# A change to a kernel

A Trainium2 kernel in raw Bass. Each change is traced through the code before it is run; then its result is given, and at the end why.

## The inputs

From the reference program:

~~~python
D_MODEL = 1024
BATCH = 1
SEQ = 1024
DEPTH = 1
DEC_BATCH = 8
DEC_SEQ = 1
PAST_LEN = 8192
PAGE_SIZE = 128
GDN_HEAD_DIM = 128
GDN_WIDTH = D_MODEL // 2
GDN_HEADS = GDN_WIDTH // GDN_HEAD_DIM
GDN_CHUNK = 64
CONV_WIDTH = 4
S5_CH_PER_GROUP = 16
S5_WIDTH = D_MODEL - GDN_WIDTH
S5_GROUPS = S5_WIDTH // S5_CH_PER_GROUP
S5_STATE = 64
MIX_WIDTH = GDN_WIDTH + S5_WIDTH
QKV_WIDTH = 3 * GDN_WIDTH
IN_COLS = QKV_WIDTH + GDN_WIDTH + 2 * GDN_HEADS + S5_WIDTH
N_EXPERTS = 16
N_EXPERT_GROUPS = 4
EXPERTS_PER_GROUP = N_EXPERTS // N_EXPERT_GROUPS
TOP_K = 2
D_EXPERT = 256
NORM_EPS = 1e-6
kernel_name = 'hymba_gdn_s5_grouped_moe_step'
~~~

The reference program's inputs, by name, type and shape:

~~~text
x_prompt: float32 [1, 1024, 1024]
x_sample: float32 [8, 1, 1024]
c_prompt: float32 [1, 1024]
c_sample: float32 [8, 1024]
state_conv: float32 [1, 8, 3, 1536]
state_gdn: float32 [1, 8, 4, 128, 128]
state_s5_re: float32 [1, 8, 32, 64]
state_s5_im: float32 [1, 8, 32, 64]
norm1_g: float32 [1, 1024]
norm2_g: float32 [1, 1024]
w_ada: float32 [1, 1024, 6144]
b_ada: float32 [1, 6144]
w_in: float32 [1, 1024, 2568]
conv_w: float32 [1, 4, 1536]
a_log: float32 [1, 4]
dt_bias: float32 [1, 4]
gdn_norm_g: float32 [1, 128]
s5_lambda_re: float32 [1, 32, 64]
s5_lambda_im: float32 [1, 32, 64]
s5_log_dt: float32 [1, 32]
s5_b_re: float32 [1, 32, 64, 16]
s5_b_im: float32 [1, 32, 64, 16]
s5_c_re: float32 [1, 32, 16, 64]
s5_c_im: float32 [1, 32, 16, 64]
s5_d: float32 [1, 512]
s5_glu_w: float32 [1, 512, 512]
s5_glu_b: float32 [1, 512]
s5_norm_g: float32 [1, 512]
w_out: float32 [1, 1024, 1024]
w_router: float32 [1024, 16]
b_router: float32 [16]
w_gate: float32 [1, 16, 1024, 256]
w_up: float32 [1, 16, 1024, 256]
w_down: float32 [1, 16, 256, 1024]
final_g: float32 [1024]
~~~

## The kernel

This version passes the check below. Parts that the changes do not touch are left out, as marked.

~~~python
from contextlib import ExitStack
import concourse.bass as bass
from concourse import mybir
ALU = mybir.AluOpType
ACT = mybir.ActivationFunctionType
AX = mybir.AxisListType
F32 = mybir.dt.float32
I32 = mybir.dt.int32
U32 = mybir.dt.uint32
P = 128
D = 1024
KD = D // P
SEQ = 1024
NT = SEQ // P
DEC = 8
T = SEQ + DEC
HEADS = 4
GW = 512
# ... lines 19 to 22 left out
CH = 16
ST = 64
LAGS = 8
NCH = SEQ // LAGS
# ... lines 27 to 34 left out
    def did(self, ins, name=None):
        ins.then_inc(self.sem, 1)
        self.n += 1
        if name is not None:
            self.at[name] = self.n
# ... lines 40 to 44 left out
def emit(nc, A, O, marks):
    ctx = ExitStack()
    def sem(name):
        return ctx.enter_context(nc.semaphore(name))
    def steps(name):
        return Steps(sem(name), marks.setdefault(name, {}))
    def dram(name, shape, dt=F32):
        return nc.dram_tensor(name, shape, dt, kind="Internal").ap()
    with ctx:
        sb = lambda name, shape, dt=F32: ctx.enter_context(nc.sbuf_tensor(name, shape, dt))
        ps = [ctx.enter_context(nc.psum_tensor(f"bank{i}", [P, 512], F32)) for i in range(8)]
# ... lines 56 to 62 stand in the diff
        B_ADA, N1G, N2G, CONVW, GNG, SNG = 0, 48, 56, 64, 112, 113
        def bc(ap, shape, axis=2):
            return ap.unsqueeze(axis).to_broadcast(shape)
        def room(flat):
            at = [0]
            def part(rows, *shape):
                size = 1
                for n in shape:
                    size *= n
                v = flat[0:rows, at[0]:at[0] + size]
                at[0] += size
                assert at[0] <= flat.shape[1]
                if len(shape) == 2:
                    v = v.rearrange("p (a b) -> p a b", b=shape[1])
                elif len(shape) == 3:
                    v = v.rearrange("p (a b c) -> p a b c", b=shape[1], c=shape[2])
                return v
            return part
        mid = ctx.enter_context(ExitStack())
        msb = lambda name, shape, dt=F32: mid.enter_context(nc.sbuf_tensor(name, shape, dt))
        V = msb("V", [P, GROUPS, LAGS, CH])
        Vd_room = msb("Vd", [P, GW])
        Vd = Vd_room[0:DEC, :]
        NG = 8
# ... lines 87 to 96 left out
        s5 = {n: A["s5_" + n][0] for n in ("lambda_re", "lambda_im", "log_dt", "b_re", "b_im", "c_re", "c_im", "d")}
        ROUND = 12582912.0
        mid2 = ctx.enter_context(ExitStack())
        msb = lambda name, shape, dt=F32: mid2.enter_context(nc.sbuf_tensor(name, shape, dt))
        ZO = msb("ZO", [P, 18, GW])
        Z, Og = ZO[:, 0:9, :], ZO[:, 9:18, :]
        X = ZO[:, :, :].rearrange("p i n -> p (i n)").rearrange("p (i d) -> p i d", d=D)
        gates = msb("gates", [P, 9, 8])
        qkvT = msb("qkvT", [P, MQ, T])
# ... lines 106 to 109 left out
        HB, BL = NT * HEADS, 32
# ... lines 111 to 115 left out
        l_d, t_d, tt_d = (dram(n, (HB * 4, BL * BL)) for n in ("l_d", "t_d", "tt_d"))
        l_out, l_in, t_out, t_in = sem("l_out"), sem("l_in"), sem("t_out"), sem("t_in")
        def heads(ap):
            return ap.rearrange("p (h n) -> p h n", h=HEADS)
        def Lh(c):
            return heads(Og[:, c, :])
# ... lines 122 to 128 stand in the diff
        crow_room = s2.enter_context(nc.sbuf_tensor("crow_room", [P, QKV], F32))
        crows, sqT = crow_room[0:3 * DEC, :], crow_room[:, 0:T]
        newrows = crows[0:11, :]
        scratch = room(Og[:, :, :].rearrange("p i n -> p (i n)"))
        lamrow = scratch(GROUPS, 2, P)
        drow = scratch(GROUPS, CH)
        lr, li, dtl = (scratch(P, GROUPS) for _ in range(3))
        B1, wt = scratch(P, GROUPS, CH), scratch(P, GROUPS, CH)
# ... lines 137 to 139 left out
        gate_rows = scratch(P, T)
        assert gate_rows.shape[1] == T
# ... lines 142 to 144 left out
        P8 = pick8 = small[:, 48:56]
        zu_part = [crow1.rearrange("p q n -> p (q n)"), crow_room[:, 0:512]]
        preflat = pre[:, :, :].rearrange("p b t -> p (b t)")
        R_ = [heads(preflat[:, 0:512]), heads(preflat[:, 1536:2048])]
        D0 = preflat[:, 512:1536].rearrange("p (b h n) -> p b h n", b=2, h=HEADS)
        Lx = preflat[:, 0:1024].rearrange("p (i j) -> p i j", j=BL)
        Tx = preflat[:, 1024:2048].rearrange("p (i j) -> p i j", j=BL)
        s5_land, s5_x0, s5_c, hp_land = sem("s5_land"), sem("s5_x0"), sem("s5_c"), sem("hp_land")
        w_in_v = A["w_in"][0].rearrange("(k p) n -> p k n", p=P)
        BIG = 1e30
        w_cols = [0, 512, 1024, QKV, QKV + GW + 8]
        w_land, w_first = [sem("w_in_a"), sem("w_in_b")], sem("w_first")
        cland, vland = sem("c_land"), sem("vec_land")
# ... lines 158 to 166 stand in the diff
        vflat = V[:, :, :, :].rearrange("p g j c -> p (g j c)")
        w_ada = A["w_ada"][0].rearrange("(k p) n -> p k n", p=P)
        def ada_in(h, k):
            flat, at = (qflat, k) if h == 0 else (vflat, k) if k < 4 else (qflat, k + 4)
            return flat[:, at * D:(at + 1) * D].rearrange("p (n c) -> p n c", n=2)
        rows = [(A["b_ada"][0], 48), (A["norm1_g"][0], 8), (A["norm2_g"][0], 8),
                (A["conv_w"][0].rearrange("i n -> (i n)"), 48), (A["gdn_norm_g"][0], 1),
                (A["s5_norm_g"][0], 4)]
        zland = sem("zland")
        NE = NG * (NCH + 1)
# ... lines 177 to 184 left out
        SLOTS = 2 * T // P + EXPERTS
        ys_d = dram("ys_d", ((SLOTS + 4) * P, D))
        gate_land, conv_land, conv_out = sem("gate_land"), sem("conv_land"), sem("conv_out")
        pe, act, dve, pool = steps("s2_pe"), steps("s2_act"), steps("s2_dve"), steps("s2_pool")
        with nc.Block() as block:
            @block.sync
            def _(sp):
                def load_ada(h):
# ... lines 193 to 200 stand in the diff
                            sp.dma_start(X[:, i, :], A["x_prompt"][0, i * P:(i + 1) * P, :]).then_inc(x_land[n], 16)
                        else:
                            sp.dma_start(X[0:DEC, NT, :], A["x_sample"].rearrange("b o d -> (b o) d")).then_inc(x_land[n], 16)
                load_ada(0)
                sp.dma_start(w_ring[:, 0, :, 0:256], w_in_v[:, :, 0:256]).then_inc(w_first, 16)
                load_ada(1)
                sp.dma_start(crows[:, :], A["state_conv"][0].rearrange("b i n -> (b i) n")).then_inc(conv_land, 16)
                sp.dma_start(w_ring[:, 0, :, 256:512], w_in_v[:, :, 256:512]).then_inc(w_land[0], 16)
                with nc.allow_non_contiguous_dma(reason="eight gate columns"):
                    pool.wait(sp, "w_gates")
                    sp.dma_start(w_gates[:, :, 0:8], w_in_v[:, :, QKV + GW:QKV + GW + 8]).then_inc(gate_land, 16)
                def s5_constants():
                    sp.dma_start(hp[:, 0, :], A["dt_bias"][0:1, :].to_broadcast([P, HEADS])).then_inc(hp_land, 16)
                    sp.dma_start(hp[:, 1, :], A["a_log"][0:1, :].to_broadcast([P, HEADS])).then_inc(hp_land, 16)
# ... lines 215 to 218 left out
                    sp.dma_start(drow[:, :], s5["d"].rearrange("(g c) -> g c", c=CH)).then_inc(s5_land, 16)
                    b_re, b_im = (s5[n].rearrange("g p c -> p g c") for n in ("b_re", "b_im"))
                    for dst, src in ((B1[0:ST], b_re), (B1[ST:P], b_im), (B2[0:ST], b_im), (B2[ST:P], b_re)):
                        sp.dma_start(dst, src).then_inc(s5_land, 16)
                    c_re, c_im = (s5[n].rearrange("(q g) c p -> (g c) q p", q=4) for n in ("c_re", "c_im"))
                    for dst, src in ((crow1[:, :, 0:ST], c_re), (crow1[:, :, ST:P], c_im), (crow2[:, :, 0:ST], c_im), (crow2[:, :, ST:P], c_re)):
                        sp.dma_start(dst, src).then_inc(s5_c, 16)
                    for n, name in enumerate(("state_s5_re", "state_s5_im")):
                        sp.dma_start(x0row[:, :, n * ST:(n + 1) * ST], A[name][0].rearrange("(x b) g p -> (b g) x p", x=2)).then_inc(s5_x0, 16)
# ... lines 228 to 232 left out
                for q in range(1, 5):
                    pe.wait(sp, f"chunk{q - 2}" if q >= 2 else "adaT1")
                    sp.dma_start(w_ring[:, q % 2], w_in_v[:, :, w_cols[q]:w_cols[q] + 512]).then_inc(w_land[q % 2], 16)
# ... lines 236 to 246 left out
                l_v = l_d.rearrange("(b c h) (i j) -> b c i h j", b=4, h=HEADS, i=BL)
                for c in range(NT):
                    dve.wait(sp, f"L{c}")
                    for b in range(4):
                        rows_ = slice(b * BL, (b + 1) * BL)
                        sp.dma_start(l_v[b, c], Lh(c)[rows_, :, rows_]).then_inc(l_out, 16)
                sp.wait_ge(l_out, 16 * 4 * NT)
                sp.dma_start(Lx, l_d.rearrange("p (i j) -> p i j", i=BL)).then_inc(l_in, 16)
# ... lines 255 to 257 left out
                sp.dma_start(O["conv_s"][0, :, 0:2, :], A["state_conv"][0, :, 1:3, :]).then_inc(conv_out, 16)
                sp.wait_ge(conv_out, 48)
                dve.wait(sp, "T")
                sp.dma_start(t_d.rearrange("p (i j) -> p i j", i=BL), Tx).then_inc(t_out, 16)
                dve.wait(sp, "TT")
                sp.dma_start(tt_d.rearrange("p (i j) -> p i j", i=BL), Lx).then_inc(t_out, 16)
            @block.tensor
            def _(t):
                pool.wait(t, "ident")
# ... lines 267 to 273 stand in the diff
                for i in range(9):
                    n = P if i < NT else DEC
                    dve.wait(t, f"xs{i}")
                    for half_ in range(2):
# ... lines 278 to 280 left out
                        for k in range(4):
                            mm = t.transpose(ps[b][:, k * P:k * P + n], X[0:n, i, (4 * half_ + k) * P:(4 * half_ + k + 1) * P], ident[0:n, 0:n])
                        pe.did(mm, f"xT{half_}_{i}")
                def ada(h):
# ... lines 285 to 289 left out
                    for k in range(KD):
                        if k % 2 == 0:
                            t.wait_ge(ada_land[h][k // 2], 32)
                        for n in range(2):
                            j = 32 * (2 * n + k % 2)
                            mm = t.matmul(ps[6][j:j + 32, :], cP[:, k, :], ada_in(h, k)[:, n, :], start=(k < 2), stop=(k >= KD - 2))
                    pe.did(mm, f"ada{h}")
                def ada_turn(h):
# ... lines 298 to 302 left out
                    dve.wait(t, f"ada_row{h}")
# ... lines 304 to 317 left out
                def modulated(h):
                    dve.wait(t, f"hT{h}")
                    act.wait(t, f"hT{h}")
# ... lines 321 to 373 left out
                for step in range(2):
                    q = 3 + step
                    t.wait_ge(w_land[q % 2], 16 * (q // 2 + 1))
                    for i in range(9):
# ... lines 378 to 400 left out
                        if b == 1:
                            dve.wait(t, "crow")
# ... lines 403 to 413 left out
                        if 4 <= b < 8:
                            for m in (2 * (b - 4), 2 * (b - 4) + 1):
                                act.wait(t, f"sq{m}")
# ... lines 417 to 429 left out
                        if 8 <= b < 12:
                            for c in (2 * (b - 8), 2 * (b - 8) + 1):
                                if c >= 2:
                                    dve.wait(t, f"R{c - 2}")
# ... lines 434 to 452 left out
            @block.scalar
            def _(a):
                at = 0
                for v, n in rows:
# ... lines 457 to 469 stand in the diff
                def evict(i):
                    n = P if i < NT else DEC
                    pe.wait(a, f"xT0_{i}")
                    act.did(a.activation(hT[:, 0:4, i * P:i * P + n], ps[i % 3][:, :].rearrange("p (k n) -> p k n", k=4)[:, :, 0:n], ACT.Copy), f"ev0_{i}")
# ... lines 474 to 483 left out
                for h in range(2):
# ... lines 485 to 489 left out
                    for k in (4 * h + 1, 4 * h + 3):
                        act.did(a.activation(hT[:, k, 0:SEQ], hT[:, k, 0:SEQ], ACT.Identity, scale=A1[:, k, 0:1], bias=modT[:, k, 0:1]), f"hT{h}")
# ... lines 492 to 579 left out
            def _(g):
# ... lines 581 to 646 left out
                for c in range(NT):
                    dve.wait(g, f"R{c}")
# ... lines 649 to 661 left out
            def _(v):
# ... lines 663 to 669 left out
                def inverse_rms(lo, hi, name):
                    act.wait(v, f"ss{hi - 1}")
# ... lines 672 to 732 left out
                    dve.did(v.tensor_scalar(crow2[:, :, :], crow2[:, :, :], -1.0, None, ALU.mult), "crow")
# ... lines 734 to 865 left out
                pe.wait(v, "ss")
# ... lines 867 to 902 left out
                for i in range(BL - 1):
                    rows, cols = BL - 1 - i, i + 1
                    part = sub[:, 0:rows * cols].rearrange("p (i j) -> p i j", j=cols)
                    dve.drain(v)
                    dve.did(v.tensor_tensor(part, bc(Lx[:, i + 1:BL, i], [P, rows, cols]), bc(Tx[:, i, 0:cols], [P, rows, cols], 1), ALU.mult))
                    dve.drain(v)
                    dve.did(v.tensor_tensor(Tx[:, i + 1:BL, 0:cols], Tx[:, i + 1:BL, 0:cols], part, ALU.subtract), "T")
                dve.drain(v)
                dve.did(v.tensor_copy(Lx, Tx.rearrange("p i j -> p j i")), "TT")
# ... lines 912 to 924 stand in the diff
        ids_d = dram("ids_d", (BLOCKS * P, 1), I32)
        ids_zero, ids_clear = s3.enter_context(nc.sbuf_tensor("ids_zero", [P, BLOCKS], I32)), sem("ids_clear")
        s_out, s_in_land = sem("gdn_out"), sem("gdn_state_in")
# ... lines 928 to 952 stand in the diff
        def at_t(c):
            return hT[:, 0:HEADS, c * P:(c + 1) * P]
        def kd_t(c):
            return hT[:, HEADS:2 * HEADS, c * P:(c + 1) * P]
        with nc.Block() as block:
            @block.sync
            def _(sp):
                sp.wait_ge(t_out, 32)
                for dst, src in ((Yd, tt_d), (Xd, t_d)):
                    for b in range(4):
                        rows = slice(b * BL, (b + 1) * BL)
                        sp.dma_start(dst[rows], src[b * HB:(b + 1) * HB].rearrange("c (i j) -> i c j", i=BL)).then_inc(t_in, 16)
                pool.wait(sp, "no_ids")
                sp.dma_start(ids_d.rearrange("(p b) o -> p (b o)", p=P), ids_zero[:, :]).then_inc(ids_clear, 16)
                for b in range(DEC):
                    sp.dma_start(Sd[:, b], A["state_gdn"][0, b].rearrange("h k v -> k h v")).then_inc(s_in_land, 16)
                dve.wait(sp, f"Sd{HEADS - 1}_1")
                for b in range(DEC):
                    sp.dma_start(O["gdn_s"][0, b].rearrange("h k v -> k h v"), Sd[:, b]).then_inc(s_out, 16)
# ... lines 972 to 976 left out
            def _(g):
# ... lines 978 to 991 left out
                for c in range(NT):
                    act.wait(g, f"egb{c}")
# ... lines 994 to 1012 left out
                pool.did(g.tensor_tensor(ud, ud, vdb, ALU.add), "ud")
# ... lines 1014 to 1035 left out
            def _(t):
# ... lines 1037 to 1054 left out
                for c in range(1, NT):
                    if c >= 2:
                        dve.wait(t, f"R{c - 2}")
                        act.wait(t, f"egb{c - 2}")
# ... lines 1059 to 1070 left out
                def abc_qk():
                    pool.wait(t, "qk_prod")
                    dve.wait(t, "a8")
# ... lines 1074 to 1083 left out
                def decode_outer(h, half_):
                    pool.wait(t, f"Um{h}_{half_}")
                    if h or half_:
                        dve.wait(t, f"Sd{h}_0" if half_ else f"Sd{h - 1}_1")
# ... lines 1088 to 1110 left out
                def merge(c, step):
# ... lines 1112 to 1122 left out
                    elif step == 2:
                        dve.wait(t, f"dX1_{c}")
                        pool.wait(t, f"diag{c}")
# ... lines 1126 to 1148 left out
                for c in range(NT):
                    b = c % 2
                    for l in range(2):
                        if c > 0:
                            dve.wait(t, f"S{c - 1}_{l}")
                        else:
                            pool.wait(t, "XS")
                            act.wait(t, "rows")
                            dve.wait(t, f"R{NT - 1}")
                            act.wait(t, f"egb{NT - 1}")
# ... lines 1159 to 1199 left out
            def _(a):
                for c in range(NT):
                    b = c % 2
                    dve.wait(a, f"R{c}")
# ... lines 1204 to 1279 left out
            def _(v):
# ... lines 1281 to 1290 left out
                dve.did(v.tensor_tensor(a8, bc(ad, [DEC, HEADS, DEC]), bc(ident[0:DEC, 0:DEC], [DEC, HEADS, DEC], 1), ALU.mult), "a8")
                decay(0)
                for c in range(NT):
                    b = c % 2
                    act.wait(v, f"egb{c}")
# ... lines 1296 to 1303 left out
                pe.wait(v, "abc")
                dve.did(v.tensor_copy(abc, ps[3][:, 0:32].rearrange("p (h b) -> p h b", h=HEADS)))
                dve.did(v.tensor_tensor(qkr, ps[3][0:DEC, 64:96:8], rqk, ALU.mult), "qkr")
                def decode_add(h, half_):
                    pe.wait(v, f"outer{h}_{half_}")
                    pool.wait(v, f"Sd{h}")
# ... lines 1310 to 1324 left out
                def merge1(c):
                    b = c % 2
                    pe.wait(v, f"dY1_{c}")
                    pool.wait(v, f"diag{c}")
# ... lines 1329 to 1369 left out
                        merge2(c + 1)
                mean_square(NT - 1)
                gated_norm(NT - 1)
        s3.close()
# ... lines 1374 to 1381 stand in the diff
        X1 = t4("X1", [P, DEC, GROUPS])
        Ec2, Es2 = t4("Ec", [P, 2, NG, NCH + 1]), t4("Es", [P, 2, NG, NCH + 1])
        W = t4("W", [P, NG, LAGS, CH])
# ... lines 1385 to 1402 stand in the diff
        e_land = [sem("e_land0"), sem("e_land1")]
        def load_phases(sp, q):
# ... lines 1405 to 1411 stand in the diff
        tt_land, s5_out = sem("tt_land"), sem("s5_out")
        pe, act, dve, pool = steps("s4_pe"), steps("s4_act"), steps("s4_dve"), steps("s4_pool")
        with nc.Block() as block:
            @block.sync
            def _(sp):
# ... lines 1417 to 1422 left out
                for q in range(4):
# ... lines 1424 to 1428 left out
                    for j in range(LAGS):
                        sp.dma_start(TT[j * CH:(j + 1) * CH, :, j:LAGS, :], Kt[:, :, 0:LAGS - j, :]).then_inc(tt_land, 16)
# ... lines 1431 to 1442 left out
            def _(g):
# ... lines 1444 to 1453 left out
                for q in range(4):
                    gs, Es = slice(q * NG, (q + 1) * NG), Es2[:, q % 2]
                    for bnk in range(2):
                        dve.wait(g, f"rot{q}_{bnk}")
# ... lines 1458 to 1460 left out
            def _(t):
# ... lines 1462 to 1480 left out
                def turn_ada(q):
                    act.wait(t, f"ada_row{q}")
# ... lines 1483 to 1489 left out
                for q in range(4):
# ... lines 1491 to 1500 left out
                    for x in range(NG):
                        mm = t.matmul(ps[4 + x // 4][0:CH, (x % 4) * P:(x % 4 + 1) * P], Bb[:, gs[x], :],
                                      CL[:, x, 0:LAGS, :].rearrange("p k c -> p (k c)"), start=True, stop=True)
                    pe.did(mm, f"K{q}")
                    act.wait(t, f"U{q}")
                    for x in range(NG):
                        if x % 4 == 0:
                            act.wait(t, f"BM{q}_{x // 4}")
                        t.matmul(ps[x // 4][:, (x % 4) * P:(x % 4 + 1) * P], BM[:, x, :], U[:, x, :], start=True, stop=True)
                        mm = t.matmul(ps[2 + x // 4][:, (x % 4) * P:(x % 4 + 1) * P], BS[:, x, :], U[:, x, :], start=True, stop=True)
# ... lines 1511 to 1520 left out
                    for x in range(NG):
                        mm = t.matmul(ps[7][:, x * DEC:(x + 1) * DEC], BM[:, x, :], Ud[:, x, 1, :], start=False, stop=(x == NG - 1), skip_group_check=True)
                    pe.did(mm, f"x1_{q}")
                    if q > 0:
                        act.wait(t, f"yp{q - 1}")
                    dve.wait(t, f"K{q}")
# ... lines 1527 to 1536 stand in the diff
                    if q < 3:
                        turn_inputs(q + 1)
                    act.wait(t, f"ada_row{q}")
                    dve.wait(t, f"zc{q}")
                    dve.wait(t, f"K{q}")
                    t.wait_ge(tt_land, 16 * LAGS * (q + 1))
                    for x in range(NG):
                        dst = ps[4 + x // 4][:, (x % 4) * P:(x % 4 + 1) * P]
                        t.matmul(dst, U[:, x, :], TT[:, x].rearrange("p j c -> p (j c)"), start=True, stop=False)
                        t.matmul(dst, Zc[:, x, :], CL[:, x, 1:LAGS + 1, :].rearrange("p k c -> p (k c)"), start=False, stop=False)
                        mm = t.matmul(dst, Zs[:, x, :], CS[:, x].rearrange("p k c -> p (k c)"), start=False, stop=True)
                    pe.did(mm, f"yp{q}")
                    for x in range(NG):
                        dst = ps[6][0:DEC, x * CH:(x + 1) * CH]
                        t.matmul(dst, Ud[:, x, 0, :], TT[:, x, 0, :], start=True, stop=False)
# ... lines 1552 to 1560 left out
                pe.did(mm, "states")
            @block.scalar
            def _(a):
                for q in range(4):
                    pe.wait(a, f"U{q}")
# ... lines 1566 to 1572 stand in the diff
                        pe.wait(a, f"x1_{q - 1}")
                    for bnk in range(2):
                        src = ps[bnk][:, :].rearrange("p (g n) -> p g n", g=4)
                        part = slice(4 * bnk, 4 * bnk + 4)
                        act.did(a.activation(BM[:, part, :], src, ACT.Copy))
                        act.did(a.activation(BS[:, part, 0:ST], src[:, :, ST:P], ACT.Copy))
                        act.did(a.activation(BS[:, part, ST:P], src[:, :, 0:ST], ACT.Copy, scale=-1.0), f"BM{q}_{bnk}")
                    pe.wait(a, f"x1_{q}")
                    act.did(a.activation(X1[:, :, q * NG:(q + 1) * NG].rearrange("p b g -> p g b"),
                                         ps[7][:, 0:NG * DEC].rearrange("p (g b) -> p g b", g=NG), ACT.Copy), f"x1_{q}")
                    if q > 0:
                        pe.wait(a, f"adaT{q - 1}")
                    for c in range(2):
                        pe.wait(a, f"ada{2 * q + c}")
                        act.did(a.activation(ada_row[:, c * 512:(c + 1) * 512], ps[4 + c][:, :], ACT.Copy), f"ada_row{q}")
                    pe.wait(a, f"yp{q}")
                    for bnk in range(2):
                        c0 = (q * NG + 4 * bnk) * CH
                        for x in range(4):
                            act.did(a.activation(Yt[:, 0:LAGS, c0 + x * CH:c0 + (x + 1) * CH],
                                                 ps[4 + bnk][:, x * P:(x + 1) * P].rearrange("p (j c) -> p j c", j=LAGS), ACT.Gelu_apprx_tanh), f"yp{q}")
                    pe.wait(a, f"y{q}")
                    act.did(a.activation(Yt[0:DEC, LAGS, q * P:(q + 1) * P], ps[6][0:DEC, 0:P], ACT.Gelu_apprx_tanh), f"yd{q}")
# ... lines 1596 to 1599 left out
            def _(v):
# ... lines 1601 to 1604 left out
                def decode_inputs(q):
                    if q > 0:
                        pe.wait(v, f"U{q - 1}")
# ... lines 1608 to 1610 left out
                def tables(q):
# ... lines 1612 to 1619 left out
                    if q > 0:
                        pe.wait(v, f"BM{q - 1}")
# ... lines 1622 to 1633 left out
                for q in range(4):
                    gs, Ec, Es = slice(q * NG, (q + 1) * NG), Ec2[:, q % 2], Es2[:, q % 2]
                    pe.wait(v, f"K{q}")
                    if q > 0:
                        v.wait_ge(tt_land, 16 * LAGS * q)
# ... lines 1639 to 1648 left out
                    for bnk in range(2):
                        part = slice(4 * bnk, 4 * bnk + 4)
                        src, turned = (ps[x + bnk][:, :].rearrange("p (g n) -> p g n", g=4) for x in (0, 2))
                        tt(zin[:, part], src, Ec[:, part, 1:NCH + 1], ALU.mult)
                        tt(z2[:, part], turned, Es[:, part, 1:NCH + 1], ALU.mult, f"rot{q}_{bnk}")
                    if q == 0:
                        pool.wait(v, "clear")
                    for x in range(NG):
                        pool.wait(v, f"zin{q}_{x // 4}")
                        dve.did(v.tensor_tensor_scan(zs[:, x, 1:NCH + 1], rho[:, q * NG + x:q * NG + x + 1].to_broadcast([P, NCH]),
                                                     zin[:, x, :], 0.0, ALU.mult, ALU.add), f"scan{q}")
                    if q > 0:
                        pe.wait(v, f"y{q - 1}")
                    tt(Zc[:, :, :], zs[:, :, 0:NCH], Ec[:, :, 0:NCH], ALU.mult)
                    dve.did(v.tensor_tensor(Zs[:, :, :], zs[:, :, 0:NCH], Es[:, :, 0:NCH], ALU.mult))
                    for n, tab in enumerate((Ec, Es)):
                        dve.did(v.tensor_tensor(zl[:, n, gs], zs[:, :, NCH], tab[:, :, NCH], ALU.mult), f"zc{q}")
# ... lines 1666 to 1671 left out
                                                bc(vecT[:, B_ADA + m0:B_ADA + m0 + 8], [P, 8, 9]), ALU.add), f"mod{n}")
        s4a.close()
        X2 = sb("X2", [P, 9, D])
        combine = sb("combine", [P, 9, 2])
# ... lines 1676 to 1682 stand in the diff
        t6 = lambda name, shape, dt=F32: s6.enter_context(nc.sbuf_tensor(name, shape, dt))
        H2 = t6("H2", [P, 9, D])
        h2_flat = H2[:, :, :].rearrange("p i d -> p (i d)")
        gsq, glu_b = h2_flat[:, 0:GW], h2_flat[:, D:D + GW]
        glu_w = h2_flat[:, 2 * D:2 * D + 4 * GW].rearrange("p (k n) -> p k n", k=4)
        G = h2_flat[:, 9 * D - 9 * GW:9 * D].rearrange("p (i n) -> p i n", i=9)
        g_land = sem("glu_land")
        gpe, gact, gdve = steps("s5_pe"), steps("s5_act"), steps("s5_dve")
        def glu_sync(sp):
            sp.dma_start(glu_w, A["s5_glu_w"][0].rearrange("(k p) n -> p k n", p=P)).then_inc(g_land, 16)
            sp.dma_start(glu_b, A["s5_glu_b"][0:1, :].to_broadcast([P, GW])).then_inc(g_land, 16)
            sp.dma_start(w_out[:, :, :], A["w_out"][0].rearrange("(k p) n -> p k n", p=P)).then_inc(land6, 16)
            sp.dma_start(X2[:, 0:NT, :], A["x_prompt"][0].rearrange("(i p) d -> p i d", p=P)).then_inc(land6, 16)
            sp.dma_start(X2[0:DEC, NT, :], A["x_sample"].rearrange("b o d -> (b o) d")).then_inc(land6, 16)
            for n in range(2):
                sp.dma_start(w_r[:, :, n, :], A["w_router"].rearrange("(k p) e -> p k e", p=P)).then_inc(rland, 16)
            sp.dma_start(b_r[:, :], A["b_router"].unsqueeze(0).to_broadcast([P, EXPERTS])).then_inc(rland, 16)
        def glu_tensor(t):
            for i in range(9):
                n = P if i < NT else DEC
                if i >= 2:
                    gact.wait(t, f"y1T{i - 2}")
                for k in range(4):
                    mm = t.transpose(ps[i % 2][:, k * P:k * P + n], Yt[0:n, i, k * P:(k + 1) * P], ident[0:n, 0:n])
# ... lines 1707 to 1716 left out
            for i in range(9):
                n = P if i < NT else DEC
                gact.wait(t, f"y1T{i}")
# ... lines 1720 to 1728 left out
            for b in range(6):
                if b >= 2:
                    act.wait(t, f"rowP{b - 2}")
                for k in range(4 * (b % 2), 4 * (b % 2) + 4):
                    src = A2[:, k, :] if b // 2 == 1 else modT[:, (GT1, None, SH2)[b // 2] + k, :]
# ... lines 1734 to 1737 left out
        def glu_scalar(a):
            for i in range(9):
                n = P if i < NT else DEC
                gpe.wait(a, f"y1T{i}")
# ... lines 1742 to 1761 left out
        def glu_vector(v):
# ... lines 1763 to 1776 left out
            def mean(r):
                lo, hi = (0, 6, 9)[r:r + 2]
                gact.wait(v, f"ss{hi - 1}")
# ... lines 1780 to 1827 left out
        def load_gate_up(sp, e, b):
            for dst, src in ((wgu[:, b, :, 0:FE], wg_v), (wgu[:, b, :, FE:2 * FE], wu_v)):
                sp.dma_start(dst, src[bass.ds(e, 1)].rearrange("o p k f -> (o p) k f")).then_inc(gu_in[b], 16)
# ... lines 1831 to 1835 left out
        cnt, before = r6(*EE), r6(P, 10, EXPERTS)
# ... lines 1837 to 1863 left out
        yo = [moe_room(P, D) for p in range(2)]
# ... lines 1865 to 1880 left out
                with eng.If(it < used):
                    body(it)
            if tail is not None:
                tail(*(eng.value_load(exp_t[0:1, EXPERTS + n:EXPERTS + n + 1], min_val=n * EXPERTS // 2 - 1, max_val=n * PAIRS - 1) for n in (1, 2)))
# ... lines 1885 to 1896 stand in the diff
            dve.wait(sp, "slots")
            with sp.Fori(1, EXPERTS // 2) as it:
                for b in range(2):
                    done = sp.value_load(exp_t[0:1, bass.ds(it * 2 + (b - 1), 1)], min_val=1, max_val=SLOTS)
# ... lines 1901 to 1989 left out
        def moe_scalar(a):
            def out(it, p, s):
# ... lines 1992 to 1994 left out
                a.activation(yo[p][:, 0:512], ps[5][:, :], ACT.Copy).then_inc(y_half, 1)
                a.activation(yo[p][:, 512:D], ps[6][:, :], ACT.Copy).then_inc(y_sb, 1)
# ... lines 1997 to 1999 left out
            def body(it):
                for p in range(2):
# ... lines 2002 to 2008 left out
                    a.activation(sg[p][:, :], ps[2 + p][:, 0:FE], ACT.Silu).then_inc(silu_sb, 1)
                    if not (static and s == 0):
                        out(it - 1 + p, 1 - p, s - 1)
            def tail(it, s):
                out(it, 1, s)
                for p in range(2):
                    a.wait_ge(y_out[p], it * 16 + 16)
                    a.activation(sg[p][:, 0:1], sg[p][:, 0:1], ACT.Copy).then_inc(silu_sb if p == 0 else y_done, 1)
# ... lines 2017 to 2054 left out
        def fin_gpsimd(g):
            dve.wait(g, "pos")
            g.wait_ge(y_done, 1)
            for i in range(9):
                n = P if i < NT else DEC
                if i >= YA:
                    fpe.wait(g, f"mix{i - YA}")
                for j in range(2):
                    g.indirect_dma_start(ya[i % YA][0:n, j, :], None, ys_d, bass.IndirectOffsetOnAxis(ap=pos[0:n, i, j:j + 1], axis=0)).then_inc(ygot[i % YA], 16)
        def fin_tensor(t):
# ... lines 2065 to 2069 left out
            for i in range(9):
                n = P if i < NT else DEC
                fact.wait(t, f"diag{i}")
                if i == 1:
                    fact.wait(t, "gt2")
                t.wait_ge(ygot[i % YA], 32 * (i // YA + 1))
# ... lines 2076 to 2108 left out
        def fin_vector(v):
            fact.wait(v, "gt2")
            v.wait_ge(fland, 16)
            for i in range(11):
# ... lines 2113 to 2122 left out
                if 1 <= i < 10:
                    m = P if i - 1 < NT else DEC
                    fact.wait(v, f"ss{i - 1}")
# ... lines 2126 to 2136 left out
        with nc.Block() as block:
            @block.sync
            def _(sp):
# ... lines 2140 to 2152 left out
                sp.dma_start(fg, A["final_g"].unsqueeze(0).to_broadcast([P, D])).then_inc(fland, 16)
# ... lines 2154 to 2205 left out
            def route(t, i):
# ... lines 2207 to 2217 left out
                wr = w_rg if i < NT else w_r
# ... lines 2219 to 2239 left out
            def _(t):
                glu_tensor(t)
                def decode_rows(n):
                    for half_ in range(2):
# ... lines 2244 to 2248 left out
                        for k in range(4 * half_, 4 * half_ + 4):
                            src = A2[:, k, :] if n == 1 else modT[:, (GT1, None, SH2)[n] + k, :]
# ... lines 2251 to 2353 left out
            def _(v):
# ... lines 2355 to 2426 left out
                for at, i in enumerate(ORDER):
# ... lines 2428 to 2448 left out
                    act.wait(v, f"ss{i}")
# ... lines 2450 to 2550 left out
def program(new_core, shapes):
    marks = {}
    for _ in range(2):
        nc = new_core()
        A = {n: nc.dram_tensor("in_" + n, shape, F32, kind="ExternalInput").ap() for n, shape in shapes}
# ... lines 2556 to 2567 left out
~~~

## The check

Each version is built for the chip and then run in the instruction-level simulator with its race detector on. The run must end, and the outputs must be finite and agree with the reference within bounds. A version can fail by a data race, a semaphore race, a deadlock, NaN or inf, wrong values, a read of memory that it has not written, or a refusal by the build. The simulator fills memory that was never written with NaN and refuses most reads of bytes that still belong to an earlier tile. The race detector takes semaphore waits and drains, with what follows from them, as order. Queue order serves between TensorE's matmuls and transposes, except in the row-tile case below; on another engine it does not order a compute instruction's write after an earlier compute instruction's read, whatever the distance. It also counts as data races, when nothing orders them, two engines on one PSUM bank and 32-partition quadrant, reads included; two matmuls from different row tiles of one tiling mode into one bank and quadrant; and two Pool instructions in which different Q7 cores both read or both write the same 16 partitions, the cores being counted from each operand's start partition. A wait on an engine's compute instruction covers its earlier compute instructions. Most reads of SBUF or PSUM bytes last written under another tensor's name are refused, padding included.

## Change 1, to the kernel above

~~~diff
--- before.py
+++ after.py
@@ -56,7 +56,8 @@
         ident = sb("ident", [P, P])
         vecT = sb("vecT", [P, 117])
         modT = sb("modT", [P, 48, 9])
-        hT = sb("hT", [P, KD, T])
+        hw = sb("hw", [P, KD, T + D])
+        hT, wr = hw[:, :, 0:T], hw[:, :, T:T + D]
         tail = sb("tail", [P, MQ, 3 + DEC])
         small = sb("small", [P, 64])
         cT = sb("cT", [P, KD, 9])
@@ -122,7 +123,7 @@
         ad, adb = small[0:DEC, 32:36], small[0:DEC, 36:40]
         adq, rqk, qkr = small[0:DEC, 40:44], small[0:DEC, 44:48], small[0:DEC, 48:52]
         s2 = ctx.enter_context(ExitStack())
-        w_ring = s2.enter_context(nc.sbuf_tensor("w_ring", [P, 2, KD, 512], F32))
+        w_ring = wr.rearrange("p k (b n) -> p b k n", b=2)
         w_gates = s2.enter_context(nc.sbuf_tensor("w_gates", [P, KD, 32], F32))
         pre = s2.enter_context(nc.sbuf_tensor("pre", [P, 2, 3 + T], F32))
         convd = s2.enter_context(nc.sbuf_tensor("convd", [P, MQ, 3, DEC], F32))
@@ -158,9 +159,8 @@
         x_land = [sem(f"x_land{n}") for n in range(4)]
         ada_land = [[sem(f"ada_land{h}_{n}") for n in range(4)] for h in range(2)]
         XG = ((0, 1), (2, 3), (4, 5), (6, 7, 8))
-        early = room(w_ring[:, 1].rearrange("p k n -> p (k n)"))
-        crow, sq, vrow = early(9, D), early(P, D), early(117, P)
-        ada_row, cP = early(P, 2, 512), early(P, KD, 32)
+        crow, sq, vrow = w_ring[0:9, 1, 0:2, :], w_ring[:, 1, 2:4, :], w_ring[0:117, 1, 4, 0:P]
+        ada_row, cP = w_ring[:, 1, 5:7, :], w_ring[:, 1, 7, 0:KD * 32].rearrange("p (k n) -> p k n", k=KD)
         A1 = Q1.rearrange("p q n -> p (q n)")[:, 0:72].rearrange("p (k n) -> p k n", k=KD)
         pickq = Q2.rearrange("p q n -> p (q n)")[:, 0:18].rearrange("p (n b) -> p n b", n=2)
         qflat = qkvT[:, :, :].rearrange("p m t -> p (m t)")
@@ -193,8 +193,8 @@
                     for k in range(KD):
                         src = w_ada[:, k, 0:2 * D].rearrange("p (n h c) -> p h n c", n=2, h=2)[:, h]
                         sp.dma_start(ada_in(h, k), src).then_inc(ada_land[h][k // 2], 16)
-                sp.dma_start(crow[0:1, :], A["c_prompt"]).then_inc(cland, 16)
-                sp.dma_start(crow[1:9, :], A["c_sample"]).then_inc(cland, 16)
+                sp.dma_start(crow[0:1], A["c_prompt"].rearrange("b (h c) -> b h c", h=2)).then_inc(cland, 16)
+                sp.dma_start(crow[1:9], A["c_sample"].rearrange("b (h c) -> b h c", h=2)).then_inc(cland, 16)
                 for n, tiles in enumerate(XG):
                     for i in tiles:
                         if i < NT:
@@ -267,7 +267,7 @@
                 t.wait_ge(cland, 32)
                 act.wait(t, "silu_c")
                 for k in range(KD):
-                    mm = t.transpose(ps[7][:, k * 9:k * 9 + 9], crow[:, k * P:(k + 1) * P], ident[0:9, 0:9])
+                    mm = t.transpose(ps[7][:, k * 9:k * 9 + 9], crow[:, k // 4, (k % 4) * P:(k % 4 + 1) * P], ident[0:9, 0:9])
                 t.wait_ge(vland, 16 * 6)
                 mm = t.transpose(ps[7][:, 128:128 + 117], vrow[:, :], ident[0:117, 0:117])
                 pe.did(mm, "vec")
@@ -457,13 +457,13 @@
                     a.dma_start(vrow[at:at + n, :], v.rearrange("(m p) -> m p", p=P)).then_inc(vland, 16)
                     at += n
                 a.wait_ge(cland, 32)
-                act.did(a.activation(crow[:, :], crow[:, :], ACT.Silu), "silu_c")
+                act.did(a.activation(crow, crow, ACT.Silu), "silu_c")
                 dve.wait(a, "clear_ss")
                 def squares(i):
                     n = P if i < NT else DEC
                     a.wait_ge(x_land[min(i // 2, 3)], 32 if i < 6 else 48)
                     act.drain(a)
-                    act.did(a.activation(sq[0:n, :], X[0:n, i, :], ACT.Square, accum_out=small[0:n, i:i + 1]), f"ss{i}")
+                    act.did(a.activation(sq[0:n], X[0:n, i, :].rearrange("p (h c) -> p h c", h=2), ACT.Square, accum_out=small[0:n, i:i + 1]), f"ss{i}")
                 def root(part, name):
                     dve.wait(a, "ms" + name)
                     act.did(a.activation(small[:, part], small[:, part], ACT.Sqrt), "rms" + name)
@@ -912,13 +912,13 @@
         s2.close()
         s3 = ctx.enter_context(ExitStack())
         t3 = lambda name, shape: s3.enter_context(nc.sbuf_tensor(name, shape, F32))
+        dec = t3("dec", [P, 256])
+        Yd, Xd = t3("Yd", [P, HB, BL]), t3("Xd", [P, HB, BL])
         egl = t3("egl", [P, NT, HEADS])
-        W3 = t3("W3", [P, 3328])
+        W3 = [wr[:, i, 512:1024] for i in range(KD)]
         Y = t3("Y", [P, 2, HEADS, P])
         XS = t3("XS", [P, 1024])
-        Yd, Xd = t3("Yd", [P, HB, BL]), t3("Xd", [P, HB, BL])
-        Sd = t3("Sd", [P, DEC, HEADS, P])
-        dec = t3("dec", [P, 768])
+        Sd = wr[:, :, 0:512].rearrange("p b (h n) -> p b h n", h=HEADS)
         REGION = -(-T // P)
         BLOCKS = EXPERTS * REGION + 4
         h2_d = dram("h2_d", (T, D))
@@ -928,25 +928,24 @@
         X1 = XS[:, 0:512].rearrange("p (b h n) -> p b h n", b=2, h=HEADS)
         S = XS[:, 512:1024].rearrange("p (h n) -> p h n", h=HEADS)
         Yflat = Y[:, :, :, :].rearrange("p b h n -> p (b h n)")
-        R = W3[:, 0:512].rearrange("p (h n) -> p h n", h=HEADS)
-        D1 = W3[:, 512:1536].rearrange("p (b h n) -> p b h n", b=2, h=HEADS)
-        egb = W3[:, 1536:2048].rearrange("p (h n) -> p h n", h=HEADS)
-        knd, ud = W3[0:DEC, 2048:2560], W3[0:DEC, 2560:3072]
-        r = W3[:, 0:512].rearrange("p (h n) -> p h n", h=HEADS)
-        u = W3[:, 512:1024].rearrange("p (h n) -> p h n", h=HEADS)
-        Z1 = W3[:, 1024:1152].rearrange("p (h n) -> p h n", h=HEADS)
-        Z2 = W3[0:64, 1152:1408].rearrange("p (h n) -> p h n", h=HEADS)
-        junk = W3[:, 1408:1920].rearrange("p (h n) -> p h n", h=HEADS)
+        R = heads(W3[0])
+        D1 = wr[:, 1:3, 512:1024].rearrange("p b (h n) -> p b h n", h=HEADS)
+        egb = heads(W3[3])
+        knd, ud = W3[4][0:DEC, :], W3[5][0:DEC, :]
+        r, u = heads(W3[0]), heads(W3[1])
+        Z1 = heads(W3[2][:, 0:128])
+        Z2 = heads(W3[2][0:64, 128:384])
+        junk = heads(W3[3])
         d8 = dec[:, 0:64].rearrange("p (b c) -> p b c", b=DEC)
-        kcol = dec[:, 64:320].rearrange("p (h b c) -> p h b c", h=HEADS, b=DEC)
-        qcol = dec[:, 320:576].rearrange("p (h b c) -> p h b c", h=HEADS, b=DEC)
-        a8 = dec[0:DEC, 576:608].rearrange("p (h b) -> p h b", h=HEADS)
-        abc = dec[:, 608:640].rearrange("p (h b) -> p h b", h=HEADS)
-        ones = dec[:, 640:768]
+        kcol = W3[7][:, 0:256].rearrange("p (h b c) -> p h b c", h=HEADS, b=DEC)
+        qcol = W3[7][:, 256:512].rearrange("p (h b c) -> p h b c", h=HEADS, b=DEC)
+        a8 = dec[0:DEC, 64:96].rearrange("p (h b) -> p h b", h=HEADS)
+        abc = dec[:, 96:128].rearrange("p (h b) -> p h b", h=HEADS)
+        ones = dec[:, 128:256]
         qk_prod = dec[:, 0:32].rearrange("p (h b) -> p h b", h=HEADS)
         vdb = Og[0:DEC, NT, :]
-        qs_dec = dec[0:DEC, 64:576]
-        Um = dec[0:DEC, 64:576].rearrange("p (b n) -> p b n", b=4)
+        qs_dec = W3[7][0:DEC, :]
+        Um = W3[7][0:DEC, :].rearrange("p (b n) -> p b n", b=4)
         pe, act, dve, pool = steps("s3_pe"), steps("s3_act"), steps("s3_dve"), steps("s3_pool")
         def chunk(m, c):
             return qkvT[:, m, c * P:(c + 1) * P]
@@ -1374,8 +1373,9 @@
         mid2.close()
         s4 = ctx.enter_context(ExitStack())
         t4 = lambda name, shape: s4.enter_context(nc.sbuf_tensor(name, shape, F32))
-        y1T = t4("y1T", [P, 4, T])
-        Yt = t4("Yt", [P, 9, GW])
+        yy = t4("yy", [P, 4 * T + 9 * GW])
+        y1T = yy[:, 0:4 * T].rearrange("p (k n) -> p k n", k=4)
+        Yt = yy[:, 4 * T:4 * T + 9 * GW].rearrange("p (i n) -> p i n", i=9)
         s4a = ctx.enter_context(ExitStack())
         t4 = lambda name, shape: s4a.enter_context(nc.sbuf_tensor(name, shape, F32))
         X0r, X0i = t4("X0r", [P, GROUPS, DEC]), t4("X0i", [P, GROUPS, DEC])
@@ -1385,18 +1385,14 @@
         Wt = t4("Wt", [P, NG, LAGS + 1, CH])
         CL2 = t4("CL", [P, 2, NG, LAGS + 1, CH])
         CS2 = t4("CS", [P, 2, NG, LAGS, CH])
-        BM, BS = t4("BM", [P, NG, P]), t4("BS", [P, NG, P])
+        BM, BS, U, zin, z2, Zc, Zs, TT = (wr[:, :, i * P:(i + 1) * P] for i in range(KD))
+        TT = TT.rearrange("p g (j c) -> p g j c", j=LAGS)
         Kt = t4("Kt", [CH, NG, LAGS, CH])
-        TT = t4("TT", [P, NG, LAGS, CH])
-        U = t4("U", [P, NG, P])
         Ud = t4("Ud", [P, NG, 2, DEC])
         Vq = t4("Vq", [DEC, NG, 2 * LAGS - 1, CH])
-        zin = t4("zin", [P, NG, NCH])
-        z2 = t4("z2", [P, NG, NCH])
         zs = t4("zs", [P, NG, NCH + 1])
-        Zc, Zs = t4("Zc", [P, NG, NCH]), t4("Zs", [P, NG, NCH])
-        ada_col = [y1T[:, :, :].rearrange("p k n -> p (k n)")[:, 0:KD * 512].rearrange("p (k n) -> p k n", k=KD),
-                   hT[:, 4:8, :].rearrange("p k n -> p (k n)")[:, 0:KD * 512].rearrange("p (k n) -> p k n", k=KD)]
+        ada_col = [yy[:, 0:KD * 512].rearrange("p (k h n) -> p k h n", k=4, h=2),
+                   hT[:, 4:8, 0:SEQ].rearrange("p k (h n) -> p k h n", h=2)]
         ada_col_land = [sem("ada_col_land0"), sem("ada_col_land1")]
         ada_row = t4("ada_row", [P, D])
         cP4, pick4 = t4("cP4", [P, KD, 32]), t4("pick4", [P, 9])
@@ -1405,7 +1401,12 @@
             for n, tab in enumerate((Ec2, Es2)):
                 sp.dma_start(tab[:, q % 2].rearrange("p g n -> p (g n)"), e_d[q, n]).then_inc(e_land[q % 2], 16)
         def load_ada(sp, c):
-            sp.dma_start(ada_col[c % 2][:, :, :], w_ada[:, :, (4 + c) * 512:(5 + c) * 512]).then_inc(ada_col_land[c % 2], 16)
+            src = w_ada[:, :, (4 + c) * 512:(5 + c) * 512]
+            if c % 2 == 0:
+                sp.dma_start(ada_col[0].rearrange("p k h n -> p (k h) n"), src).then_inc(ada_col_land[0], 16)
+            else:
+                for h in range(2):
+                    sp.dma_start(ada_col[1][:, :, h, :], src[:, h::2, :]).then_inc(ada_col_land[1], 16)
         zl = t4("zl", [P, 2, GROUPS])
         xrow = t4("xrow", [P, 2, P])
         prow = t4("prow", [GROUPS, P])
@@ -1527,10 +1528,10 @@
                     if q == 0:
                         pool.wait(t, "clear")
                     for c in (2 * q, 2 * q + 1):
-                        t.wait_ge(ada_col_land[c % 2], 16 * (q + 1))
+                        t.wait_ge(ada_col_land[c % 2], 16 * (1 + c % 2) * (q + 1))
                         for k in range(KD):
                             j = 32 * (k % 4)
-                            mm = t.matmul(ps[4 + c % 2][j:j + 32, :], cP4[:, k, :], ada_col[c % 2][:, k, :], start=(k < 4), stop=(k >= 4))
+                            mm = t.matmul(ps[4 + c % 2][j:j + 32, :], cP4[:, k, :], ada_col[c % 2][:, k // 2, k % 2, :], start=(k < 4), stop=(k >= 4))
                         pe.did(mm, f"ada{c}")
                     if q > 0:
                         turn_ada(q - 1)
@@ -1566,7 +1567,7 @@
                     if q > 0:
                         pe.wait(a, f"y{q - 1}")
                     for bnk in range(2):
-                        act.did(a.activation(U[:, 4 * bnk:4 * bnk + 4, :].rearrange("p g n -> p (g n)"), ps[2 + bnk][:, :], ACT.Copy))
+                        act.did(a.activation(U[:, 4 * bnk:4 * bnk + 4, :], ps[2 + bnk][:, :].rearrange("p (g n) -> p g n", g=4), ACT.Copy))
                     act.did(a.activation(Ud[:, :, :, :].rearrange("p g v b -> p (g v b)"), ps[6][:, P:P + 2 * NG * DEC], ACT.Copy), f"U{q}")
                     pe.wait(a, f"BM{q}")
                     if q > 0:
@@ -1676,7 +1677,7 @@
         pos = sb("pos", [P, 9, 2], U32)
         slot_t = sb("slot_t", [1, SLOTS + 2, 4], I32)
         exp_t = sb("exp_t", [1, EXPERTS + 3], I32)
-        w_out = sb("w_out", [P, KD, D])
+        w_out = wr
         b_r = sb("b_r", [P, EXPERTS])
         land6, rland = sem("land6"), sem("rland")
         s6 = ctx.enter_context(ExitStack())
@@ -1885,12 +1886,12 @@
         vrows = V[:, :, :, :].rearrange("p g k c -> p (g k c)")
         yn, gt2P, fg = vrows[:, 0:2 * D].rearrange("p (b d) -> p b d", b=2), vrows[:, 2 * D:3 * D], vrows[:, 3 * D:4 * D]
         gt2D = Yt[0:DEC, :, :].rearrange("p i n -> p (i n)")[:, 3 * D:4 * D]
-        hflat2, wflat = (x[:, :, :].rearrange("p k t -> p (k t)") for x in (hT, w_out))
-        sq8 = hflat2[:, 0:2 * D].rearrange("p (b d) -> p b d", b=2)
-        sqj = hflat2[:, 2 * D:3 * D]
-        diag = hflat2[:, 3 * D:3 * D + 512].rearrange("p (b j n) -> p b j n", b=2, j=2)
+        wide = hw[:, :, :].rearrange("p k t -> p (k t)")
+        sq8 = wide[:, 0:2 * D].rearrange("p (b d) -> p b d", b=2)
+        sqj = wide[:, 2 * D:3 * D]
+        diag = wide[:, 3 * D:3 * D + 512].rearrange("p (b j n) -> p b j n", b=2, j=2)
         YA = 6
-        ya = [(wflat[:, 2 * n * D:2 * (n + 1) * D] if n < 4 else hflat2[:, 2 * (n - 2) * D:2 * (n - 1) * D]).rearrange("p (j d) -> p j d", j=2) for n in range(YA)]
+        ya = [wide[:, 2 * (n + 2) * D:2 * (n + 3) * D].rearrange("p (j d) -> p j d", j=2) for n in range(YA)]
         fland, ygot, y_fin = sem("fland"), [sem(f"ygot{n}") for n in range(YA)], [sem(f"y_fin{n}") for n in range(2)]
         fpe, fact, fdve = steps("s8_pe"), steps("s8_act"), steps("s8_dve")
         def moe_sync(sp):
~~~

### Trace

1. The diff in order.
 a. `hT` (8 rows of T=1032) and a new `wr` (8 rows of 1024) become slices of one tensor `hw`.
 b. `w_ring` becomes a view of `wr`.
 c. `crow, sq, vrow, ada_row, cP` become slices of ring slot 1.
 d. The `c_prompt`/`c_sample` DMAs, crow transposes, Silu and squares follow the new shapes.
 e. Phase 3: `dec` shrinks and moves first, `Yd, Xd` move up, and `W3`, `Sd` move into `wr`.
 f. Phase 4: `y1T, Yt` share `yy`. `ada_col` is reshaped, eight tables go into `wr`, and `load_ada` issues two DMAs for odd c with a new wait count.
 g. The `U` eviction loses its flattening.
 h. `w_out = wr`. The final buffers `sq8, sqj, diag, ya` come from `wide`.

2. Geometry of `hw`. A row is 2056 floats, so a partition holds 8·2056 = 16448 floats. `wr.rearrange("p k (b n) -> p b k n", b=2)` puts slot b at columns 512b..512b+511 of each row. `w_ring[:, q % 2]` is [128, 8, 512], the same shape as its source. `hT` stops at column 1032, exactly where `wr` starts. The last evict, i=8, writes columns 1024..1031, inside `hT`. No overlap.

3. Early slices: does any pair collide inside slot 1? crow takes rows 0-1, sq rows 2-3, vrow row 4 columns 0:128, ada_row rows 5-6, and cP row 7 columns 0:256 (8·32). All are disjoint. `crow[0:1]` is [1, 2, 512] and its source is split the same way. The transpose for k=3 reads half 0 columns 384:512. For k=4 it reads half 1 columns 0:128, which is features 512:640, and k=7 ends at 1024. Each operand is [9, 128]. Slot 1 is first overwritten by the q=1 load, behind `pe.wait(sp, ... "adaT1")`. That wait is unchanged, and the slot as a whole was the old home too.

4. Squares: both input and output are [n, 2, 512], with a per-partition accumulator. The Trainium skill's "ScalarE activation tables" says the accumulator adds the results along the free dimension. Two free dims cover the same 1024 elements, so the sum is unchanged.

5. Phase 3 starts while the `t_out` DMAs may still read `pre` of phase 2. Can a new phase 3 tensor overwrite those bytes? Phase 2 offsets, with the ring gone: w_gates 8·32·4 = 1024 bytes, 0..1024, then pre at 1024. `Lx` is 1024..5120 and `Tx` 5120..9216. Phase 3 offsets: dec 256·4 = 0..1024, Yd 32·32·4 = 1024..5120, Xd 5120..9216, egl 9216..9344. So only Yd and Xd lie over the bytes being read. Their writers are the loads after `sp.wait_ge(t_out, 32)`. egl begins exactly at the end of `Tx`, and dec lies over w_gates only. The new order of the tensors keeps this safe.

6. `Sd` and `W3` in `wr`. Sd is columns 0:512 of each row b, [P, 8, 4, 128]; W3[i] is columns 512:1024. They are disjoint. Phase 2 reads of the ring's weights are PE reads inside the previous block, and all ring loads land before those matmuls. Aliases: R/r on row 0. D1 on rows 1-2, which keeps u on D1[0] and Z1 (0:128) and Z2 (128:384) on D1[1]. egb is row 3, knd row 4, ud row 5, and kcol and qcol fill row 7, where qs_dec and Um alias them as before. `junk` now covers all of egb instead of D1[1]'s tail and 384 columns of egb. Is egb's last quarter still being read then? egb is one tile per chunk, and the old junk already overwrote three of its four heads, so its readers had to be finished by then. PE's chunk loop waits `egb7` and `R7` at c = 0. The readers' own lines are left out. `dec` now holds d8 0:64, a8 64:96, abc 96:128, ones 128:256: disjoint and exactly 256, with qk_prod over d8's 0:32 as before.

7. Phase 4 writes BM, BS, U, zin over Sd's columns. Does the output DMA from Sd, `s_out`, finish first? Lines 972 to 976 are left out. In the old layout, ZO, gates and qkvT put the phase 3 base at 86688 bytes or more past mid2's base, and Sd at +29824, about 116.5 KB. The old phase 4 stack reached about 130 KB with Zs, so zs or Zc already lay over Sd with DVE writers. Printed lines of phase 4 give those writes no s_out wait, so the passing layout likely has one earlier. The question stays partly on unseen lines, but nothing printed points to a failure.

8. Phase 4 tables: eight slices of 128 columns fill 1024 exactly. NG=8 matches the 8 rows, NCH=128 the width. TT is (j c) with 8·16 = 128. The TT DMA for j=7 writes partitions 112:128, j 7:8, matching `Kt[:, :, 0:1, :]`. The flattened U write would not merge at pitch 2056, and it is now [P, 4, 128] on both sides. TT[:, x] remains contiguous.

9. ada_col. Slot 0 is yy[0:4096] as (4, 2, 512), and `(k h)` merges. Slot 1 is hT rows 4..7, columns 0:1024. h=0 loads source k = 0,2,4,6; h=1 loads 1,3,5,7. The matmul uses [k//2, k%2]: k=5 gives row 2, half 1, which is source 5. Semaphore: even c adds 16 per turn and waits 16(q+1). Odd c adds 32 and waits 32(q+1): 32 at q=0, 128 at q=3. Can an early increment fill the count? Both DMAs of a turn must reach their full 16 to make 32. The refill must follow PE's use of the column; its issue line is left out, but it reused the same buffer before. `y1T` ends at 4128 of yy and Yt begins there: no collision with 4096.

10. `w_out = wr`: loaded by glu_sync in the block after phase 4, whose table readers are over by its end. It is [P, 8, 1024], matching the source. hT is not touched by it. Bytes stay under the name hw, so no foreign-name read arises.

11. Final buffers: sq8 0:2048, sqj 2048:3072, diag 3072:3584, ya[n] from 2(n+2)·1024, so 4096:6144 up to 14336:16384, below 16448. All are disjoint. sq8, sqj and diag now partly cover w_out rows 0 and 1. w_out's PE reads precede the expert matmuls in PE order, and ScalarE waits on those matmuls through the experts; VectorE's final part first waits on ScalarE's `gt2`. The ya gathers stay behind `g.wait_ge(y_done, 1)`. The moe_room lines are left out.

12. Space: hw adds 32768 bytes. Phases 2 and 4 give 32768 back, w_out gives 32768 back later, and phase 3 gives back 13312+16384+2048 = 31744. Phase 3 is then 18128 bytes, `ids_zero` included, against a phase 2 stack of at least 1024+8280+6144 plus convd, at about the same level, so the peak does not rise noticeably.

13. Weighing: shapes, counts and overlaps close. The riskiest new access is the early phase 3 storage over `pre` under the t_out reads, closed by `sp.wait_ge(t_out, 32)` together with the order dec, Yd, Xd. What remains is the unseen s_out wait and possible unseen flattenings of hT or W3. The forecast is a pass.

Verdict before the run: it passes the check (chance of passing: 82 in 100).

### Result

The version passed the check.

## Why change 1 passed

A near version failed with a data race:

~~~text
RaceCondition: Single-core race (core 0)
WRITE(Y) without proper synchronization with prior op READ(pre) that updates t_out to 32, but this WRITE only waited on t_out >= 0. The prior op is SDMA packets on HWDGE queue of SP (qSPDynamicHW) engines 0,1,2,3,4,5,6,7,8,9,10,11,12,13,14,15 (#116 on engine 0).
Prior Instruction I-196 :  SP DMACopy wait:S[s2_dve]>=471 out=[dt.float32@tt_d_set:[[1024, 128], [1, 1024]]] in=[dt.float32@pre_set:[[2070, 128], [1, 1024]]] queue=qSPDynamicHW mode=Copy oob_is_err=True cce_op=AluOpType.bypass single_packet=False ant_dge_precooked=True  update:S[t_out]+=16
[cut]
~~~

From that version to this one:

~~~diff
--- before.py
+++ after.py
@@ -913,11 +913,11 @@
         s3 = ctx.enter_context(ExitStack())
         t3 = lambda name, shape: s3.enter_context(nc.sbuf_tensor(name, shape, F32))
+        dec = t3("dec", [P, 256])
+        Yd, Xd = t3("Yd", [P, HB, BL]), t3("Xd", [P, HB, BL])
         egl = t3("egl", [P, NT, HEADS])
         W3 = [wr[:, i, 512:1024] for i in range(KD)]
         Y = t3("Y", [P, 2, HEADS, P])
         XS = t3("XS", [P, 1024])
-        Yd, Xd = t3("Yd", [P, HB, BL]), t3("Xd", [P, HB, BL])
         Sd = wr[:, :, 0:512].rearrange("p b (h n) -> p b h n", h=HEADS)
-        dec = t3("dec", [P, 256])
         REGION = -(-T // P)
         BLOCKS = EXPERTS * REGION + 4
~~~

The easiest break is reuse of `pre` at the phase change. SP issues the stores of `Tx` and `Lx`, which add to `t_out`, at the end of one block, and they may still read `pre` in the next. With the ring gone, `w_gates` takes bytes 0 to 1024 of the stack, `Lx` 1024 to 5120 and `Tx` 5120 to 9216. Now `dec` fills 0 to 1024, `Yd` 1024 to 5120, `Xd` 5120 to 9216, and `egl` starts at 9216. Only `Yd` and `Xd` cover the bytes being read, and their loads stand behind `sp.wait_ge(t_out, 32)`.

The near version placed `egl` first, so `Y` lay at 128 to 4224, over `Lx`, and `XS` at 4224 to 8320. The message says exactly this: WRITE(Y) against READ(pre) by I-196, the store to `tt_d` that brings `t_out` to 32, with the writer having waited only for 0. The writing instruction is cut off.

The deciding rule is the checker's, from the message: a write over bytes that a DMA reads must be ordered after that read, here by a wait on that DMA's semaphore. The Trainium skill's DMA page agrees that the completion semaphore is the ordering available. Before the change `Sd` lay over those bytes, and SP loads it after the same wait.

On a chip. No chip run of this version is shown, and a pass in the simulator leaves that open.

The trace in hindsight. Step 5 decided it: it placed `dec`, `Yd`, `Xd` and `egl` in bytes against `Lx` and `Tx` and named the wait. Its offsets recount correctly.

Step 7 rested on unseen lines. Its sum holds on the printed tensors (129824 bytes up to `Zs`, `Sd` from 116512, or higher if the left-out lines add tensors to `mid2`), but it argued from DVE writers, while the new first writers over `Sd` include ScalarE's copy into `U`, which a wait on DVE alone need not cover. Step 6's last egb readers, step 9's refill issue line, and step 11's ScalarE order after the `w_out` reads and its `moe_room` lines were also unseen. The pass settles these for the simulator's check only.

To carry over. When a buffer leaves a stack of reused SBUF and later tensors slide down, recompute in bytes which new tensor covers the source of a DMA still in flight from the previous block, and check that this tensor's first writer is ordered after that DMA, by a wait on its semaphore or by what follows from such a wait.
